# A change to a kernel

A Trainium2 kernel in raw Bass. Each change is traced through the code before it is run; then its result is given, and at the end why.

## The inputs

From the reference program:

~~~python
D_MODEL = 1024
BATCH = 1
SEQ = 512
DEPTH = 1
D_MIX = D_MODEL
HEAD_DIM = 64
GDN_HEADS = (D_MIX // 2) // HEAD_DIM
GDN_WIDTH = GDN_HEADS * HEAD_DIM
CONV_K = 4
CHUNK = 64
SWA_Q_HEADS = (D_MIX // 2) // HEAD_DIM
SWA_KV_HEADS = 2
SWA_GROUP = SWA_Q_HEADS // SWA_KV_HEADS
SWA_Q_WIDTH = SWA_Q_HEADS * HEAD_DIM
SWA_KV_WIDTH = SWA_KV_HEADS * HEAD_DIM
WINDOW = 128
BLOCK = 128
ROPE_THETA = 10000.0
N_GROUPS = 4
EXPERTS_PER_GROUP = 8
N_EXPERTS = N_GROUPS * EXPERTS_PER_GROUP
TOP_K = 2
D_EXPERT = D_MODEL // 4
EPS = 1e-6
IN_WIDTHS = (GDN_WIDTH, GDN_WIDTH, GDN_WIDTH, GDN_WIDTH, GDN_HEADS, GDN_HEADS,
             SWA_Q_WIDTH, SWA_KV_WIDTH, SWA_KV_WIDTH)
IN_WIDTH = sum(IN_WIDTHS)
MIX_OUT_WIDTH = GDN_WIDTH + SWA_Q_WIDTH
CTX_LEN = 256
GRID_W = 64
MIX_W = 2 * D_MODEL
SSD_HEADDIM = 64
SSD_W = 3 * MIX_W // 4
SSD_HEADS = SSD_W // SSD_HEADDIM
SSD_GROUPS = 4
SSD_HPG = SSD_HEADS // SSD_GROUPS
SSD_STATE = 128
SSD_CONV = 5
SSD_CHUNK = 128
N_EXPERTS_2 = 32
def setup_inputs(seed=0):
    out = dict(first_inputs(seed))
    for name, value in second_inputs(seed + 1).items():
        if name != "x":
            out[name + "_2"] = value
    return out
def setup_inputs(seed=0):
    import zlib
    import numpy as np
    out = dict(_drawn_inputs(seed))
    spreads = {}
    factors = {'b_ada': 3.31,
     'q_norm': 4.955,
     'k_norm': 5.755,
     'sinks': 64.0,
     'b_group': 8.0,
     'b_router': 7.848,
     'ctx_2': 6.586,
     'c_ctx_2': 5.926,
     'b_mod_2': 3.155,
     'norm1_w_2': 4.957,
     'norm2_w_2': 10.822,
     'conv_b_2': 25.744,
     'd_skip_2': 200.0,
     'ssd_norm_w_2': 17.064,
     'pool_scale_2': 3.242,
     'router_b_2': 16.623,
     'b1_2': 25.157,
     'b2_2': 64.0,
     'final_norm_w_2': 23.489}
    for name, (base, spread) in spreads.items():
        noise = np.random.default_rng([zlib.crc32(name.encode()), seed]).standard_normal(out[name].shape)
        drawn = base * np.exp(spread * noise) if base else spread * noise
        out[name] = jnp.asarray(drawn.astype(out[name].dtype))
    for name, factor in factors.items():
        out[name] = (out[name] * factor).astype(out[name].dtype)
    return out
~~~

## The kernel

This version passes the check below. Parts that the changes do not touch are left out, as marked.

~~~python
import math
from contextlib import ExitStack
import numpy as np
import concourse.bass as bass
from concourse import mybir
F32 = mybir.dt.float32
I32 = mybir.dt.int32
U32 = mybir.dt.uint32
ACT = mybir.ActivationFunctionType
ALU = mybir.AluOpType
AX = mybir.AxisListType
P = 128
D = 1024
T = 512
CTX = 256
KT = D // P
NT = T // P
# ... lines 18 to 20 left out
WIN = 128
# ... lines 22 to 37 left out
E = 32
FF1 = 256
FF2 = 1024
TOP1 = 2
TOP2 = 4
# ... lines 43 to 45 left out
HALF = 64
QUARTER = 32
RING = 4
# ... lines 49 to 52 left out
SUB = 16
# ... lines 54 to 62 left out
GROUPS = {"W": 1, "N": 2, "Q": 4}
ROWS = {"W": P, "N": HALF, "Q": QUARTER}
# ... lines 65 to 69 left out
        self.B = len(order) - 1
        assert sorted(order) == list(range(E)) == list(range(len(kinds))) and order[:fixed] == list(range(fixed))
        self.count = {"W": 0, "N": 0, "Q": 0}
# ... lines 73 to 86 left out
        self.rows = self.over_row + HALF * (most + 1)
        self.u0 = self.up_index(self.B)
        self.big = [kinds[r] for r in order].index("S")
# ... lines 90 to 108 left out
    def parts(self, b):
        return PARTS[self.kinds[self.order[b]]]
# ... lines 111 to 113 left out
        rank = self.order[b]
        return QUARTER * self.first_split[part] + ROWS[part] * self.number[rank][part]
    def up_index(self, b):
        return 0 if b == 0 else self.ups + self.pieces * (b - 1)
# ... lines 118 to 128 left out
        for rank, kind in enumerate(self.kinds):
# ... lines 130 to 141 left out
PLAN1 = Plan(6, "N" * 6 + "S" + "W" * 4 + "N" * 5 + "Q" * 16,
             in_turn("NNNNNN" "QQWQQWQQWQNNSNQQWQQQQQQQNN", N=[*range(6), *range(11, 16)], S=[6], W=range(7, 11), Q=range(16, 32)), 24, 2, 1)
PLAN2 = Plan(2, "TT" + "S" + "WWW" + "T" * 8 + "N" * 16 + "QQ",
             in_turn("TTNTTNNNNNNSNNNTWWNNNQTWTNTTTQNN", T=[0, 1, *range(6, 14)], S=[2], W=range(3, 6), N=range(14, 30), Q=[30, 31]), 33, 8, 4)
COLS = max(PLAN1.cols, PLAN2.cols)
# ... lines 147 to 184 left out
    first = inside & (kj >= WIN)
# ... lines 186 to 215 left out
    for i, plan in ((1, PLAN1), (2, PLAN2)):
# ... lines 217 to 221 left out
class Core:
    def __init__(self, nc, ctx, a):
# ... lines 224 to 230 left out
        self.mod1 = self.sb("mod1", [P, 48])
        self.mod2 = self.sb("mod2", [P, 48, 2])
        self.act1 = self.sb("act1", [P, KT])
        self.act2 = self.sb("act2", [P, 2, KT])
        self.mark = self.sb("mark", [P, 1])
        self.warm = self.sb("warm", [P, 1])
        self.rn = self.sb("rn", [P, T])
        self.gain = self.sb("gain", [P, 5, KT])
        self.lrow = self.sb("lrow", [P, 4 + E])
        self.ps = [ctx.enter_context(nc.psum_tensor(f"bank{i}", [P, 512], F32)) for i in range(8)]
        self.loaded = [nc.alloc_semaphore(f"piece_loaded{i}") for i in range(RING)]
        self.used = [nc.alloc_semaphore(f"piece_used{i}") for i in range(RING)]
# ... lines 243 to 245 left out
        self.seat_in = {r: [nc.alloc_semaphore(f"{r}_seat{j}_in") for j in range(SEATS)] for r in ("ex1", "ex2")}
        self.phase_sems = []
        self.pieces = []
        self.slot = []
        self.turn = []
        self.sent = 0
    def sb(self, name, shape, dt=F32):
        return self.ctx.enter_context(self.nc.sbuf_tensor(name, shape, dt))
# ... lines 254 to 263 left out
        parts = [ring[:, i * SEAT:(i + 1) * SEAT] for i in range(8)] + [spare[:, i, :] for i in range(6)]
        return parts + [hT[:, i * SEAT:(i + 1) * SEAT] for i in range(2)]
    def c(self, name, lo=0, hi=None):
        at, w = CONST[name]
        return self.cst[:, at + lo:at + (w if hi is None else hi)]
# ... lines 269 to 275 left out
        for src, slot in zip(pieces, slots):
# ... lines 277 to 292 left out
    def keep_warm(self, n, bank):
        for _ in range(n):
            self.nc.tensor.matmul(self.ps[bank][:, :], self.c("ident"), self.cst[:, 0:512], start=True, stop=True)
    def piece_done(self, i, bank=7):
        one = self.c("one")
# ... lines 298 to 307 left out
    for kk in range(k0, k1):
# ... lines 309 to 319 left out
        sb = lambda n, s: mem.enter_context(nc.sbuf_tensor(n, s, F32))
        wide = sb("m_wide", [P, KT, 32])
# ... lines 322 to 352 left out
                        last = nc.tensor.matmul(k.ps[2][:, i:i + 1], row[:, j % 2, (i % 4) * P:(i % 4 + 1) * P], k.c("one"), start=True, stop=True)
# ... lines 354 to 361 left out
                    last = nc.tensor.matmul(k.ps[3][:, :], k.c("ones"), k.hT[:, kk, :], start=kk == 0, stop=kk == KT - 1)
# ... lines 363 to 446 left out
        sb = lambda n, s, d=F32: mem.enter_context(nc.sbuf_tensor(f"p1_{n}", s, d))
# ... lines 448 to 451 left out
        small, part = sb("small", [P, 8, SUB]), sb("part", [P, 8, SUB])
        free = sq[:].rearrange("p b j n -> p (b j n)")
        gu, em = (free[:, a:a + 8 * P].rearrange("p (w h n) -> p w h n", w=2, h=4) for a in (0, 8 * P))
        rows = free[:, 16 * P:16 * P + (SUB - 1) * 8 * SUB].rearrange("p (j g n) -> p j g n", g=8, n=SUB)
# ... lines 456 to 470 left out
                        last = nc.tensor.matmul(k.ps[5][32 * j:32 * j + 32, :], k.c("pick"), sq[:, b % 2, j, :], start=True, stop=True)
# ... lines 472 to 536 left out
                            last = nc.tensor.matmul(k.ps[4][:, c:c + 1], acc[:, j % 2, i * P:(i + 1) * P], k.c("one"), start=True, stop=True)
# ... lines 538 to 553 left out
                        dve.tensor_copy(k.mark[:], k.c("one")).then_inc(k.used[k.slot[at["aux"][j]]], 1)
# ... lines 555 to 649 left out
                        act.wait_ge(s["pick"], tile // 4 - 1)
# ... lines 651 to 721 left out
def gdn_prepare_phase(k, t):
# ... lines 723 to 726 left out
    B = 2 * SUB
    with ExitStack() as mem:
        sb = lambda n, s: mem.enter_context(nc.sbuf_tensor(n, s, F32))
# ... lines 730 to 734 left out
        rows = t["swq"][:].rearrange("p a n -> p (a n)")[:, 0:(SUB - 1) * 8 * SUB].rearrange("p (j g n) -> p j g n", g=8, n=SUB)
        small, inv, part = (sb(f"g_{n}", [P, 8, SUB]) for n in ("small", "inv", "part"))
        names = ("tok_mm", "tok_sb", "small", "cum", "gu", "arg", "raw", "done", "exp", "A", "empty", "ab", "inv", "tin_mm", "tin", "zmm", "zsb", "jmm", "j16", "j32", "j64")
        s = {n: k.sem(f"g_{n}") for n in names}
        S = lambda p, w: t["S"][:, 8 * p + 4 * w:8 * p + 4 * w + 4, :]
# ... lines 740 to 977 left out
def gdn_scan_phase(k, t, ctx_piece, upto):
    nc = k.nc
    H8 = lambda ap: ap.rearrange("p (h e) -> p h e", h=GH)
    with ExitStack() as mem:
        sb = lambda n, s: mem.enter_context(nc.sbuf_tensor(n, s, F32))
        S = sb("s_state", [P, GW])
# ... lines 984 to 1133 left out
                        last = nc.tensor.matmul(k.ps[2][:, h * HD:(h + 1) * HD], t["S"][:, c * GH + h, :], r[:, h * HD:(h + 1) * HD], start=True, stop=True)
# ... lines 1135 to 1155 left out
        sb = lambda n, s: mem.enter_context(nc.sbuf_tensor(n, s, F32))
# ... lines 1157 to 1159 left out
        out = sb("a_out", [P, 2, GW])
# ... lines 1161 to 1282 left out
def output_phase(k, name, mix, first, halves, gate, keep, early, w_src, n_logits, b_row, gain, shift, room, mod=None, gated=None):
    nc = k.nc
    NM = MOD_P - CTX_P if mod is not None else 0
    with ExitStack() as mem:
# ... lines 1287 to 1294 left out
        with nc.Block() as block:
# ... lines 1296 to 1317 left out
                        last = nc.tensor.matmul(k.ps[4][:, c:c + 1], acc[:, j % 2, i * P:(i + 1) * P], k.c("one"), start=True, stop=True)
# ... lines 1319 to 1328 left out
                        last = nc.tensor.matmul(k.ps[4][:, 64:64 + n_logits], k.c("ones"), wr[:, kk, :], start=kk == 0, stop=kk == KT - 1)
# ... lines 1330 to 1332 left out
                        nc.tensor.matmul(k.ps[6][:, i:i + 1], k.hT[:, u, i * P:(i + 1) * P], k.c("one"), start=u == 0 and i == 0, stop=u == KT - 1 and i == NT - 1)
# ... lines 1334 to 1353 left out
                                nc.tensor.matmul(k.ps[6][:, :], k.c("ones"), gsq, start=False, stop=True).then_inc(s_gss, 1)
# ... lines 1355 to 1387 left out
            def _(dve):
# ... lines 1389 to 1402 left out
                        dve.tensor_copy(k.mark[:], k.c("one")).then_inc(k.used[k.slot[mod + u]], 1)
# ... lines 1404 to 1410 left out
                if NM:
# ... lines 1412 to 1414 left out
                    dve.scalar_tensor_tensor(k.gain[:, 3, :], k.mod2[:, 32:40, 0], 1.0, k.v("g2_2"), ALU.add, ALU.mult)
# ... lines 1416 to 1422 stand in the diff
        late = sb("late", [P, NT - 2, D])
        htok = lambda i: x[:, i, :] if i < 2 else late[:, i - 2, :]
# ... lines 1425 to 1427 left out
        oh = chosen_by
        asg, pre = sb("asg", [P, NT, E]), sb("pre", [P, NT, E])
# ... lines 1430 to 1443 left out
        part, rest = sb("part", [P, top, NT]), sb("rest", [P, top, NT])
# ... lines 1445 to 1452 stand in the diff
            return eng.tensor_scalar(put[:, a, :], k.c("slot", 0, QUARTER), flat(rest)[:, a:a + 1], flat(code)[:, a:a + 1], ALU.is_equal, ALU.mult)
        with nc.Block() as block:
            @block.sync
            def _(sp):
                for seat, src, landed in rest_seats:
                    sp.dma_start(seats[seat], src).then_inc(landed, 16)
                sp.wait_ge(s["sent"], 16 * NT)
            @block.tensor
            def _(pe):
                def turn_rows(n):
                    i, half = divmod(n, 2)
                    if n >= 2:
                        pe.wait_ge(s["tsb"], n - 1)
# ... lines 1466 to 1472 stand in the diff
                for i in range(NT):
                    last = nc.tensor.matmul(k.ps[4][:, 0:E], k.c("ones"), asg[:, i, :], start=i == 0, stop=i == NT - 1)
                for i in range(NT):
# ... lines 1476 to 1491 stand in the diff
                    if a >= OWN:
                        pe.wait_ge(s["put"], a - OWN + 1)
                    for g in range(4):
                        last = nc.tensor.matmul(k.ps[6][g * QUARTER:(g + 1) * QUARTER, 0:J], put[:, a, :], hot[:, a, :], **f)
                last.then_inc(s["map"], 1)
                k.keep_warm(3, 5)
            @block.scalar
            def _(act):
                act.activation(rn4[:], k.ps[6][:, 0:NT], ACT.Sqrt, scale=1.0 / D, bias=k.c("eps")).then_inc(s["rms"], 1)
                act.wait_ge(s["inverse"], 1)
                for n in range(2 * NT):
                    i, half = divmod(n, 2)
                    act.wait_ge(s["tmm"], n + 1)
                    act.activation(htok(i)[:, half * 512:(half + 1) * 512], k.ps[2 + n % 2][:, :], ACT.Copy, scale=rn4[:, i:i + 1]).then_inc(s["tsb"], 1)
# ... lines 1506 to 1511 stand in the diff
                act.wait_ge(s["exp_in"], 1)
                act.activation(m[:], m[:], ACT.Exp).then_inc(s["exp"], 1)
            @block.vector
            def _(dve):
# ... lines 1516 to 1545 left out
                run(dve.tensor_tensor(oh_flat, bm(k.c("slot", 0, E), top * NT), bc(flat(ek), E), ALU.is_equal))
                if top == TOP1:
                    dve.tensor_tensor(asg[:], oh[:, 0], oh[:, 1], ALU.add).then_inc(s["asg"], 1)
                else:
                    dve.tensor_reduce(asg[:], oh[:].rearrange("p n i e -> p i e n"), AX.X, ALU.add).then_inc(s["asg"], 1)
# ... lines 1551 to 1565 left out
                dve.tensor_tensor(m[:], logit, bm(best[:, :, 0], top), ALU.subtract).then_inc(s["exp_in"], 1)
                if hier:
# ... lines 1568 to 1579 stand in the diff
                run(dve.tensor_tensor(pos[:], rank, bm(start, NT), ALU.add))
                run(dve.tensor_reduce(num[:], blk[:].rearrange("p j e -> p e j"), AX.X, ALU.add))
# ... lines 1582 to 1595 left out
                run(dve.scalar_tensor_tensor(rest[:], part[:], -float(QUARTER), sl[:], ALU.mult, ALU.add).then_inc(s["split"], 1))
                for a in range(NA):
                    dve.tensor_scalar(hot[:, a, :], k.c("slot", 0, J), flat(part)[:, a:a + 1], None, ALU.is_equal).then_inc(s["hot"], 1)
# ... lines 1599 to 1617 left out
                col, split, n = plan.first_col, plan.first_split, plan.count
# ... lines 1619 to 1621 left out
                for g in range(4):
                    rows = slice(g * QUARTER, (g + 1) * QUARTER)
                    dve.tensor_scalar(t["index"][rows, col["N"]:plan.cols], every(what[rows, :], split["N"], 2, many)[:, :, g % 2], 2.0, float(g // 2), ALU.mult, ALU.add)
                dve.tensor_scalar(t["index"][:, col["Q"]:col["Q"] + n["Q"]], what[:, split["Q"]:split["Q"] + n["Q"]], 4.0, k.c("quarter"), ALU.mult, ALU.add)
                for g in range(4):
                    rows = slice(g * QUARTER, (g + 1) * QUARTER)
                    dve.tensor_copy(t["index"][rows, 0:n["W"]], every(what[rows, :], 0, 4, n["W"])[:, :, g])
                dve.tensor_scalar(t["table"][0:1, 0:n["W"]], every(whose[0:1, :], 0, 4, n["W"])[:, :, 0], float(E), None, ALU.add)
                dve.tensor_scalar(t["table"][0:1, col["Q"]:col["Q"] + n["Q"]], whose[0:1, split["Q"]:split["Q"] + n["Q"]], float(E), None, ALU.add)
# ... lines 1631 to 1636 stand in the diff
    k.end()
def gather_rows(k, pool, t, plan, b, parts, to, landed):
    for p, part in enumerate(parts):
        groups, at_ = GROUPS[part], plan.col(b, part)
        pool.indirect_dma_start(out=to(p)[:, 0:D // groups], out_offset=None, in_=k.a["rows"].rearrange("r (g d) -> (r g) d", g=groups),
                                in_offset=bass.IndirectOffsetOnAxis(ap=t["index"][:, at_:at_ + 1], axis=0),
                                bounds_check=T * groups - 1, oob_is_err=False).then_inc(landed, 16)
def expert_phase(k, name, t, up, down, bias, ff, plan, seats, seat_in, x, av, gain, shift, oh=None, b_down=None, shift_gate=None):
    nc = k.nc
    B, U, ND = plan.B, plan.ups, plan.downs
# ... lines 1647 to 1653 left out
    parts_of = lambda b: plan.parts(b) if b < B else "N"
    rounds = lambda b: sum(ups(p) for p in plan.parts(b))
    rounds_before = lambda b: sum(rounds(i) for i in range(b))
# ... lines 1657 to 1668 stand in the diff
        groups = GROUPS[part]
        if bias is not None:
# ... lines 1671 to 1676 left out
    u0, n_rounds = plan.u0, ups("N")
# ... lines 1678 to 1682 left out
    assert used_by(*half_free) > max(plan.prior[u0:u0 + first_free]) and used_by(*all_free) > max(plan.prior[u0:u0 + LP])
    free = lambda j: 1 if j < first_free else 2
# ... lines 1685 to 1691 stand in the diff
        if bias is not None:
            hb, u1 = sb("hb", [P, 2, 512]), k.rn[:].rearrange("p (i n) -> p i n", i=2)
            worn = CONST["rot"][0]
            assert worn + 2 * ff <= CONST["pick"][0]
            bb = [sb("bias", [P, 2 * ff])[:], k.cst[:, worn:worn + 2 * ff]]
            lead = lambda i: bb[i][0:P:32, :]
        turn_of, sign = sb("turn_of", [P, 1], I32), sb("sign", [P, 3])
        if b_down is not None:
# ... lines 1700 to 1706 stand in the diff
        last_rows = lambda i: k.a["xs"][bass.ds(i * HALF + (plan.loop_row - HALF), HALF), :]
# ... lines 1708 to 1712 left out
            return tile[:, (1024 if what == "bias" else 512) * p:]
# ... lines 1714 to 1721 left out
        def y_bank(b, p, g):
            if b < 2:
                return ((2, 7), (4, 2))[b][p]
            return 4 + g if parts_of(b)[p] == "W" else 3 if b == plan.big else 4 + p
        def x_bank(b, p, j):
            if b == plan.big and p == 1:
                return 2
            return 5 if b == plan.big + 1 else 6 + p + j // 4
        def row_columns(b, parts, p, part, kk):
            groups, rows = GROUPS[part], ROWS[part]
            per = KT // groups
            at_ = kk % per * P + kk // per * rows
            return space("xt", parts, p, xt(b))[:, at_:at_ + rows], k.ps[x_bank(b, p, kk % per)][:, at_ % 512:at_ % 512 + rows]
        with nc.Block() as block:
            @block.sync
            def _(sp):
                n = turns(sp)
                def expert(b):
                    if b < plan.fixed:
                        return b
                    at_ = plan.col(b, plan.parts(b)[0])
                    return sp.value_load(t["table"][0:1, at_:at_ + 1], min_val=0, max_val=E - 1)
                def weights(kind, e, j):
                    src, per = (up, U) if kind == "up" else (down, ND)
                    return src[bass.ds(e * per + j, 1), :, :].rearrange("a p n -> p (a n)")
                def load_bias(e, slot, parts, p):
                    one, to = bass.ds(e, 1), space("bias", parts, p, bb[slot])[0:P:32, :]
                    if parts[p] == "W":
                        src, to = bias[0][one].rearrange("a c n -> a (c n)").to_broadcast([4, 2 * ff]), to[:, 0:2 * ff]
                    elif parts[p] == "N":
                        src, to = bias[1][one].rearrange("a c n -> (a c) n"), to[:, 0:1024]
# ... lines 1753 to 1800 left out
                sp.wait_ge(s["y_sb"], n + B)
                for h in range(2):
                    sp.dma_start(last_rows(n)[:, h * 512:(h + 1) * 512], y[h * HALF:(h + 1) * HALF, 1 - y_slot, 0:512]).then_inc(s["last_out"], 16)
                sp.wait_ge(s["last_out"], 32)
            @block.gpsimd
            def _(pool):
                def gather(b):
# ... lines 1808 to 1822 stand in the diff
                    pool.indirect_dma_start(out=x[:, x_slot, 0:D // 2], out_offset=None, in_=k.a["rows"].rearrange("r (g d) -> (r g) d", g=2),
# ... lines 1824 to 1827 left out
            def _(pe):
                k.keep_warm(2, 0)
                n = turns(pe)
                def transpose_x(b, parts, slot):
                    for p, part in enumerate(parts):
                        src = space("x", parts, p, x[:, slot, :])
# ... lines 1834 to 1842 stand in the diff
                        if i == 0:
                            pe.wait_ge(seat_in[seat], turn(j))
                        w = seats[seat].rearrange("p (k n) -> p k n", k=PER_UP)[:, i, :]
                        todo = products(parts) if kk % 2 else products(parts)[::-1]
                        for q, (p, part, r) in enumerate(todo):
                            groups, rows = GROUPS[part], ROWS[part]
                            per = 8 // groups
                            at_ = kk % per * P + kk // per * rows
# ... lines 1851 to 1861 left out
                        pe.wait_ge(s["a_out"], ready(ups("W") + ups("N") - 1))
# ... lines 1863 to 1871 left out
                def down_products(b, parts, first, turn, done):
                    for f in range(FT):
# ... lines 1874 to 1879 left out
                        for p, part in todo if f % 2 else todo[::-1]:
                            groups, rows = GROUPS[part], ROWS[part]
                            if bias is None:
                                at_ = f * rows
                            else:
                                r, odd = divmod(f // 2, groups)
                                at_ = (2 * r + f % 2) * P + odd * rows
# ... lines 1887 to 1894 left out
                def x_block(b):
                    pe.wait_ge(x_in[slot_of(b)], gathers(b))
                    if b >= 3:
                        pe.wait_ge(s["a_sb"], b - 1)
                    if b == 3:
                        pe.wait_ge(s["y_sb"], 1)
                    if b_down is not None and b == plan.big:
# ... lines 1902 to 1910 stand in the diff
                    up_products(b, parts_of(b), first, lambda j: arrivals(first + j), s["used"], (lambda: x_block(b + 1)) if ahead(b) else None)
                def down_block(b):
                    pe.wait_ge(s["a_sb"], b + 1)
                    if b >= 1:
                        pe.wait_ge(s["y_sb"], b)
                    first = plan.down_index(b)
                    down_products(b, parts_of(b), first, lambda j: arrivals(first + j), s["used"])
                def down_bias(q):
                    if q < 0:
                        for i in range(NT):
                            last = nc.tensor.transpose(k.ps[2][0:E, i * P:(i + 1) * P], t["mass"][:, i, :], k.c("ident"))
                        last.then_inc(s["mass_mm"], 1)
                        return
                    pe.wait_ge(bd_in[q % 2], 16 * (q // 2 + 1))
                    if q == 0:
                        pe.wait_ge(s["mass_sb"], 1)
                    else:
                        pe.wait_ge(s["shifted"], 2 * q)
# ... lines 1929 to 1939 stand in the diff
                down_block(0)
                a_block(1)
                for b in range(2, B):
# ... lines 1943 to 1945 left out
                    if not ahead(b):
                        x_block(b + 1)
# ... lines 1948 to 1961 stand in the diff
                down_products(B, "N", u0 + LP, lambda j: arrivals(u0 + LP + j), s["loop_used"])
# ... lines 1963 to 1975 stand in the diff
                        last = act.activation(at[HALF:P, 0:HALF], k.ps[6][HALF:P, HALF:P], ACT.Copy)
# ... lines 1977 to 1981 left out
                    last.then_inc(s["a_sb"], 1)
                def silu(part, slot, bank):
                    groups = 4 // GROUPS[part]
                    gate = k.ps[bank][:, 0:512 // GROUPS[part]].rearrange("p (q t n) -> p q t n", q=groups, t=2)[:, :, 0, :]
                    act.activation(sg[:, slot, 0:256 // GROUPS[part]].rearrange("p (q n) -> p q n", q=groups), gate, ACT.Silu).then_inc(s["sig"], 1)
# ... lines 1987 to 1994 stand in the diff
                        act.wait_ge(s["used"], plan.up_index(b) + U)
                        for p, part in enumerate(parts_of(b)):
# ... lines 1997 to 2003 stand in the diff
                    act.wait_ge(s["a_mm"], b + 1)
                    copy_a(b, parts_of(b))
                def store(b):
                    act.wait_ge(s["y_sb"], b + 1)
                    for p, part in enumerate(plan.parts(b)):
                        rows, w = ROWS[part], D // GROUPS[part]
                        to = k.a["xs"][plan.row(b, part):plan.row(b, part) + rows, :]
# ... lines 2011 to 2019 stand in the diff
                turned(0)
# ... lines 2021 to 2023 left out
                for b in range(2, B):
                    next_rows(b)
                    gates(b)
# ... lines 2027 to 2033 stand in the diff
                        silu("N", 0, 0)
                    else:
                        for q in range(n_rounds):
                            act.wait_ge(s["g_min"], i * n_rounds + (all_rounds + q + 1))
                            sigmoid((all_rounds + q) % 2)
                    act.wait_ge(s["a_mm"], i + (B + 1))
# ... lines 2040 to 2047 left out
            def _(dve):
# ... lines 2049 to 2102 left out
                def copy_y(b, parts, slot):
# ... lines 2104 to 2107 left out
                    last.then_inc(s["y_sb"], 1)
                def down_bias(q):
                    if q < 0:
                        dve.wait_ge(s["mass_mm"], 1)
                        dve.tensor_copy(massT, k.ps[2][0:E, :]).then_inc(s["mass_sb"], 1)
                        return
# ... lines 2114 to 2119 stand in the diff
                    dve.wait_ge(s["used"], plan.down_index(b) + ND)
                    copy_y(b, parts_of(b), slot_of(b))
                if bias is None:
                    dve.memset(av[:], 0.0)
# ... lines 2124 to 2135 stand in the diff
                    for n_ in range(1, TOP2):
                        dve.tensor_tensor(key, oh[:, n_], bc(t["wts"][:, n_, :], E), ALU.mult)
                        dve.drain()
                        dve.tensor_tensor(t["mass"][:], t["mass"][:], key, ALU.add)
# ... lines 2140 to 2145 stand in the diff
                    if ("up", b) in (half_free, all_free):
                        dve.tensor_copy(sign[:, 0:1], k.c("one")).then_inc(s["freed"], 1)
                    if b >= 1:
                        rows_out(b - 1)
                        if ("down", b - 1) in (half_free, all_free):
# ... lines 2151 to 2156 stand in the diff
                        dve.wait_ge(b_in[slot_of(B)], i * 16 + biases(B))
                        spread_bias(bb[slot_of(B)][:, 0:512 * n_rounds])
                        dve.wait_ge(s["up_mm"], i * (n_rounds - 1) + (all_rounds - B + 1))
                        add_bias(all_rounds, 0, bb[slot_of(B)][:, 0:512])
                        dve.wait_ge(s["loop_used"], i * LP + U)
                        add_bias(all_rounds + 1, 1, bb[slot_of(B)][:, 512:1024])
                        dve.wait_ge(s["sig"], i * n_rounds + (all_rounds + 1))
# ... lines 2164 to 2398 left out
def ssd_prepare_phase(k, t):
    nc = k.nc
    NTT = NT + NC_
    W = NTT * DT_C
# ... lines 2403 to 2805 left out
SPARE = [(i, None) for i in range(8, SEATS - 2)]
def two_blocks(nc, a):
    ctx = ExitStack()
    with ctx:
# ... lines 2810 to 2837 left out
        with ExitStack() as block1:
            spare = block1.enter_context(nc.sbuf_tensor("x1_spare", [P, 6, SEAT], F32))
            seats = k.seats(spare)
            early, late = seat_loads(seats, PLAN1, a["up1"], a["down1"], k.seat_in["ex1"], SPARE + [(4, 2), (5, 2), (0, 0), (1, 0)])
            with ExitStack() as mem:
                def sb(n, s, d=F32):
                    t[n] = mem.enter_context(nc.sbuf_tensor(f"t_{n}", s, d))
# ... lines 2845 to 2867 left out
                output_phase(k, "o1", t["mix"], p_out1, 1, lambda m: k.mod1[:, 16 + m:17 + m], p_in2, early, a["w_rt"], 4 + E, k.r("b_rt"),
                             k.gain[:, 1, :], k.mod1[:, 24:32], t["wr"][:], mod=p_mod)
# ... lines 2870 to 2876 stand in the diff
            spare = block2.enter_context(nc.sbuf_tensor("x2_spare", [P, 6, SEAT], F32))
            seats = k.seats(spare)
            early, late = seat_loads(seats, PLAN2, a["up2"], a["down2"], k.seat_in["ex2"], SPARE + [(4, 2), (5, 2), (6, 3), (7, 3), (0, 0), (1, 0)])
            flat = spare[:].rearrange("p s n -> p (s n)")
            with ExitStack() as mem:
                def sb(n, s, d=F32):
                    t[n] = mem.enter_context(nc.sbuf_tensor(f"u_{n}", s, d))
# ... lines 2884 to 2902 left out
                output_phase(k, "o2", t["mix"], p_out2, 2, lambda m: k.mod2[:, 16 + m, 0:1], p_out2 + 4, early, a["w_rt2"], E, k.r("b_rt2"),
                             k.gain[:, 3, :], k.mod2[:, 24:32, 0], t["zy"][:, XT % 2, :], gated=t["zy"][:, (XT - 1) % 2, :])
# ... lines 2905 to 2911 stand in the diff
    return k
# ... lines 2913 to 2971 left out
~~~

## The check

Each version is built for the chip and then run in the instruction-level simulator with its race detector on. The run must end, and the outputs must be finite and agree with the reference within bounds. A version can fail by a data race, a semaphore race, a deadlock, NaN or inf, wrong values, a read of memory that it has not written, or a refusal by the build. The simulator fills memory that was never written with NaN and refuses most reads of bytes that still belong to an earlier tile.

## Change 1, to the kernel above

~~~diff
--- before.py
+++ after.py
@@ -1416,7 +1416,7 @@
                 dve.wait_ge(s_row, 1)
                 dve.tensor_tensor(k.lrow[:, 0:n_logits], k.ps[4][:, 64:64 + n_logits], b_row, ALU.add)
     k.end()
-def router_phase(k, name, t, n_logits, top, hier, stage, plan, seats, rest_seats, x, chosen_by):
+def router_phase(k, name, t, n_logits, top, hier, stage, plan, seats, rest_seats, x, chosen_by, gain, shift):
     nc = k.nc
     with ExitStack() as mem:
         sb = lambda n, s, d=F32: mem.enter_context(nc.sbuf_tensor(f"{name}_{n}", s, d))
@@ -1445,8 +1445,12 @@
         hot, put = sb("hot", [P, NA, J]), sb("put", [P, NA, QUARTER])
         flat = lambda ap: ap[:].rearrange("p n i -> p (n i)")
         zero = sb("zero", [P, E])
+        first = plan.parts(0)
+        wide = sum(ROWS[part] for part in first)
+        per_bank = 512 // wide
+        sel, pick = sb("sel", [P, NT]), sb("pick", [P, NT, wide])
         names = ("rms", "inverse", "tmm", "tsb", "gexp_in", "gexp", "exp_in", "exp", "asg", "pre", "counts", "rank", "beats", "order", "chosen", "params",
-                 "split", "hot", "put", "map", "sent")
+                 "split", "hot", "put", "map", "sent", "sel", "pick", "first_mm", "first_sb")
         s = {n: k.sem(f"{name}_{n}") for n in names}
         lead, leadc, params = k.c(f"lead{stage}"), k.c(f"leadc{stage}"), k.c(f"params{stage}")
         def place_token(eng, a):
@@ -1466,7 +1470,7 @@
                     for j in range(4):
                         last = nc.tensor.transpose(k.ps[2 + n % 2][:, j * P:(j + 1) * P], k.xT[:, 4 * half + j, i * P:(i + 1) * P], k.c("ident"))
                     last.then_inc(s["tmm"], 1)
-                for n in range(5):
+                for n in range(6):
                     turn_rows(n)
                 pe.wait_ge(s["asg"], 1)
                 fl = lambda a: a[:].rearrange("p i e -> p (i e)")
@@ -1476,16 +1480,23 @@
                     last = nc.tensor.matmul(k.ps[7][0:E, 256:257], asg[:, i, :], k.c("one"), start=i == 0, stop=i == NT - 1)
                 last.then_inc(s["counts"], 1)
                 nc.tensor.matmul(k.ps[1][:, 0:NT * E], k.c("lt"), fl(asg), start=True, stop=False)
-                turn_rows(5)
+                pe.wait_ge(s["pre"], 1)
+                nc.tensor.matmul(k.ps[1][:, 0:NT * E], k.c("ones"), fl(pre), start=False, stop=True).then_inc(s["rank"], 1)
+                turn_rows(6)
                 pe.wait_ge(s["beats"], 1)
                 nc.tensor.matmul(k.ps[5][0:E, 0:E], k.c("ones", 0, E)[0:E, :], beats[:], start=True, stop=True).then_inc(s["order"], 1)
-                pe.wait_ge(s["pre"], 1)
-                nc.tensor.matmul(k.ps[1][:, 0:NT * E], k.c("ones"), fl(pre), start=False, stop=True).then_inc(s["rank"], 1)
+                turn_rows(7)
                 pe.wait_ge(s["chosen"], 1)
                 nc.tensor.matmul(k.ps[0][:, 0:PARAMS * E], k.c("ones")[0:E, :], chosen[:].rearrange("p a e -> p (a e)"), start=True, stop=True).then_inc(s["params"], 1)
-                turn_rows(6)
-                turn_rows(7)
-                k.keep_warm(4, 7)
+                pe.wait_ge(s["tsb"], 2 * NT)
+                for i in range(NT):
+                    pe.wait_ge(s["pick"], i + 1)
+                    for kk in range(KT):
+                        c = kk % per_bank * wide
+                        bank = 2 + kk // per_bank
+                        last = nc.tensor.matmul(k.ps[bank][:, c:c + wide], htok(i)[:, kk * P:(kk + 1) * P], pick[:, i, :],
+                                                start=i == 0 and kk % per_bank == 0, stop=i == NT - 1 and (kk == KT - 1 or kk % per_bank == per_bank - 1))
+                last.then_inc(s["first_mm"], 1)
                 for a in range(NA):
                     f = dict(start=a == 0, stop=a == NA - 1)
                     pe.wait_ge(s["hot"], min(2 * a + 2, a + OWN + 1))
@@ -1506,6 +1517,16 @@
                     if half:
                         act.wait_ge(s["tsb"], n + 1)
                         act.dma_start(k.a["rows"][i * P:(i + 1) * P, :], htok(i)).then_inc(s["sent"], 16)
+                act.wait_ge(s["sent"], 16 * NT)
+                act.wait_ge(s["first_mm"], 1)
+                for kk in range(KT):
+                    c = kk % per_bank * wide
+                    for p, part in enumerate(first):
+                        groups, rows = GROUPS[part], ROWS[part]
+                        per = KT // groups
+                        at_ = 512 * p + kk % per * P + kk // per * rows
+                        act.activation(x[:, 0, at_:at_ + rows], k.ps[2 + kk // per_bank][:, c:c + rows], ACT.Identity, scale=gain(kk), bias=shift(kk))
+                        c += rows
                 if hier:
                     act.wait_ge(s["gexp_in"], 1)
                     act.activation(gl[:], gl[:], ACT.Exp).then_inc(s["gexp"], 1)
@@ -1568,12 +1589,13 @@
                     dve.tensor_tensor(gl[:], lg[:, :, 0:4], bc(gm[:], 4), ALU.subtract).then_inc(s["gexp_in"], 1)
                 dve.wait_ge(s["order"], 1)
                 dve.scalar_tensor_tensor(chosen[:], bm(k.ps[5][0:E, 0:E], PARAMS), k.c("token", 0, 1)[0:E, :], bc(params[0:E, :], E), ALU.is_equal, ALU.mult).then_inc(s["chosen"], 1)
+                dve.wait_ge(s["rank"], 1)
+                rank = k.ps[1][:, 0:NT * E].rearrange("p (i e) -> p i e", i=NT)
+                dve.scalar_tensor_tensor(sel[:], rank[:, :, 0], 1.0, asg[:, :, 0], ALU.add, ALU.mult).then_inc(s["sel"], 1)
                 dve.wait_ge(s["params"], 1)
                 run(dve.tensor_copy(prm[:].rearrange("p a e -> p (a e)"), k.ps[0][:, 0:PARAMS * E]))
                 w0, total, start, jump1, rest_of = (prm[:, i, :] for i in range(PARAMS))
-                rank = k.ps[1][:, 0:NT * E].rearrange("p (i e) -> p i e", i=NT)
                 run(dve.tensor_tensor(over[:], cnt[:], total, ALU.subtract))
-                dve.wait_ge(s["rank"], 1)
                 dve.tensor_tensor(blk[:], bm(over[:], 8), bc(k.c("thresh"), E), ALU.is_gt)
                 dve.tensor_tensor(far[:, 0], rank, bm(w0, NT), ALU.is_ge)
                 dve.tensor_tensor(far[:, 1], rank, bm(total, NT), ALU.is_ge)
@@ -1631,6 +1653,9 @@
                 dve.tensor_scalar(t["table"][0:1, col["N"]:plan.cols], every(whose[0:1, :], split["N"], 2, many)[:, :, 0], float(E), None, ALU.add)
             @block.gpsimd
             def _(pool):
+                pool.wait_ge(s["sel"], 1)
+                for i in range(NT):
+                    pool.tensor_scalar(pick[:, i, :], k.c("slot", 0, wide), 1.0, sel[:, i:i + 1], ALU.add, ALU.is_equal).then_inc(s["pick"], 1)
                 pool.wait_ge(s["split"], 1)
                 for a in range(OWN, NA):
                     place_token(pool, a).then_inc(s["put"], 1)
@@ -1657,12 +1682,12 @@
     stores = lambda b: sum(GROUPS[p] for p in plan.parts(b))
     slot_of = lambda b: b % 2
     same_slot = lambda b: [i for i in range(min(b, B)) if slot_of(i) == slot_of(b)]
-    gathers = lambda b: 16 * (sum(len(plan.parts(i)) for i in same_slot(b)) + len(parts_of(b)))
+    gathers = lambda b: 16 * (sum(len(plan.parts(i)) for i in same_slot(b) if i) + len(parts_of(b)))
     stored = lambda b: 16 * sum(stores(i) for i in same_slot(b))
     quiet = plan.big - 6
-    ahead = lambda b: bias is None and 4 <= b < B - 1 and b + 1 not in (plan.big, plan.big + 1)
+    ahead = lambda b: b == 0 and bias is not None or bias is None and 4 <= b < B - 1 and b + 1 not in (plan.big, plan.big + 1)
     assert b_down is None or all(plan.parts(b) == "N" for b in range(quiet, plan.big))
-    biases = gathers
+    biases = lambda b: 16 * (sum(len(plan.parts(i)) for i in same_slot(b)) + len(parts_of(b)))
     arrivals = lambda i: 16 * (plan.turn[i] + 1)
     activated = rounds_before
     def columns_of(part, r, g):
@@ -1685,7 +1710,7 @@
     with ExitStack() as mem:
         sb = lambda n, s, d=F32: mem.enter_context(nc.sbuf_tensor(f"{name}_{n}", s, d))
         xts = sb("xt", [P, 1 if bias is not None else 2, D])
-        xt = lambda b: xts[:, 0 if bias is not None else slot_of(min(b, B - 1)), :]
+        xt = lambda b: x[:, 0, :] if b == 0 else xts[:, 0 if bias is not None else slot_of(min(b, B - 1)), :]
         sg = sb("sg", [P, 2, 256])
         at = sb("at", [P, FT * P])
         y = sb("y", [P, 2, D])
@@ -1700,7 +1725,7 @@
             bd = [sb("bd", [E, 2 * P])[:], k.cst[0:E, worn + 2 * ff:worn + 2 * ff + 2 * P]]
             massT = k.cst[0:E, CONST["le"][0]:CONST["le"][0] + T]
             assert worn + 2 * ff + 2 * P <= CONST["token"][0]
-        names = ("x_mm", "x_sb", "x_first", "up_mm", "g_min", "sig", "h_free", "a_out", "a_mm", "a_sb", "y_sb", "used", "loop_used", "freed", "index", "b_clear", "last_out", "mass_mm", "mass_sb", "shift_mm", "shifted")
+        names = ("x_mm", "x_sb", "x_dve", "slot_clear", "up_mm", "g_min", "sig", "h_free", "a_out", "a_mm", "a_sb", "y_sb", "used", "loop_used", "freed", "index", "b_clear", "last_out", "mass_mm", "mass_sb", "shift_mm", "shifted")
         s = {n: k.sem(f"{name}_{n}") for n in names}
         x_in, y_out, b_in, bd_in = ([k.sem(f"{name}_{n}{i}") for i in range(2)] for n in ("x_in", "y_out", "b_in", "bd_in"))
         turns = lambda eng: eng.value_load(t["table"][0:1, COLS:COLS + 1], min_val=1, max_val=plan.most + 1)
@@ -1808,15 +1833,18 @@
                     if b == plan.big:
                         pool.wait_ge(s["used"], plan.last_before_big + 1)
                     gather_rows(k, pool, t, plan, b, parts_of(b), lambda p: space("x", parts_of(b), p, x[:, slot_of(b), :]), x_in[slot_of(b)])
-                gather(0)
                 gather(1)
                 n = turns(pool)
-                for b in range(B):
+                pool.wait_ge(s["used"], plan.up_index(0) + U)
+                pool.memset(x[:, 0, :], 0.0).then_inc(s["slot_clear"], 1)
+                pool.wait_ge(s["slot_clear"], 1)
+                gather(2)
+                for b in range(1, B):
                     if b + 2 <= B:
-                        pool.wait_ge(s["x_mm"], b + 1)
+                        pool.wait_ge(s["x_mm"], b)
                         gather(b + 2)
                 with pool.Fori(0, n) as i:
-                    pool.wait_ge(s["x_mm"], i + (B + 1))
+                    pool.wait_ge(s["x_mm"], i + B)
                     pool.tensor_copy(turn_of[:], t["index"][:, bass.ds(i + (plan.loop_col + 1), 1)]).then_inc(s["index"], 1)
                     pool.wait_ge(s["index"], i + 1)
                     pool.tensor_tensor(sign[:, 2:3], k.c("one"), k.c("one"), ALU.mult)
@@ -1834,9 +1862,13 @@
                         for j in range(8 // GROUPS[part]):
                             last = nc.tensor.transpose(k.ps[x_bank(b, p, j)][:, j % 4 * P:(j % 4 + 1) * P], src[:, j * P:(j + 1) * P], k.c("ident"))
                     last.then_inc(s["x_mm"], 1)
+                def copied(count):
+                    pe.wait_ge(s["x_sb"], count)
+                    if bias is None:
+                        pe.wait_ge(s["x_dve"], count)
                 def up_products(b, parts, first, turn, done, between=None):
                     for kk in range(KT):
-                        if kk == 2 and between is not None:
+                        if kk == (5 if b == 0 else 2) and between is not None:
                             between()
                         j, i = divmod(kk, PER_UP)
                         seat = plan.seat[first + j]
@@ -1902,9 +1934,8 @@
                         pe.wait_ge(s["shifted"], KT)
                     transpose_x(b, parts_of(b), slot_of(b))
                 def up_block(b):
-                    pe.wait_ge(s["x_sb"], b + 1)
-                    if b == 0 and len(parts_of(0)) > 1:
-                        pe.wait_ge(s["x_first"], 1)
+                    if b:
+                        copied(b)
                     if b == plan.big:
                         pe.wait_ge(s["a_sb"], b)
                     first = plan.up_index(b)
@@ -1929,11 +1960,11 @@
                     for i in range(2):
                         nc.tensor.matmul(k.ps[2 + i][:, :], bd[q % 2][:, i * P:(i + 1) * P], massT, start=True, stop=True).then_inc(s["shift_mm"], 1)
                 def a_block(b):
-                    pe.wait_ge(s["x_sb"], b + 2)
+                    copied(b + 1)
                     transpose_a(b, parts_of(b), lambda q: activated(b) + (q + 1))
-                x_block(0)
                 up_block(0)
-                x_block(1)
+                if not ahead(0):
+                    x_block(1)
                 up_block(1)
                 x_block(2)
                 a_block(0)
@@ -1948,14 +1979,14 @@
                     down_block(b - 1)
                     a_block(b)
                 with pe.Fori(0, n) as i:
-                    pe.wait_ge(s["x_sb"], i + (B + 1))
+                    copied(i + B)
                     up_products(B, "N", u0, lambda j: i * 16 + arrivals(u0 + j), s["loop_used"])
                     pe.wait_ge(x_in[x_slot], i * 16 + (x_before + 16))
                     pe.wait_ge(s["a_sb"], i + B)
                     transpose_x(B + 1, "N", x_slot)
                     pe.wait_ge(s["y_sb"], i + (B - 1))
                     down_products(B, "N", u0 + U, lambda j: i * 16 + arrivals(u0 + U + j), s["loop_used"])
-                    pe.wait_ge(s["x_sb"], i + (B + 2))
+                    copied(i + (B + 1))
                     transpose_a(B, "N", lambda q: i * n_rounds + (activated(B) + q + 1))
                 pe.wait_ge(s["a_sb"], n + B)
                 pe.wait_ge(s["y_sb"], n + (B - 1))
@@ -1963,13 +1994,13 @@
             @block.scalar
             def _(act):
                 n = turns(act)
-                def copy_x(b, parts, upto=None, done="x_sb", share=0, shares=1):
-                    todo = [(p, part, kk) for p, part in enumerate(parts[:upto]) for kk in range(KT)]
+                def copy_x(b, parts, share=0, shares=1):
+                    todo = [(p, part, kk) for p, part in enumerate(parts) for kk in range(0, KT, 2 if bias is None else 1)]
                     for p, part, kk in todo[len(todo) * share // shares:len(todo) * (share + 1) // shares]:
                         to, of = row_columns(b, parts, p, part, kk)
                         last = act.activation(to, of, ACT.Identity, scale=gain(kk), bias=shift(kk))
                     if share == shares - 1:
-                        last.then_inc(s[done], 1)
+                        last.then_inc(s["x_sb"], 1)
                 def copy_a(b, parts):
                     if bias is None and parts == "Q":
                         act.activation(at[0:HALF, 0:HALF], k.ps[6][0:HALF, 0:HALF], ACT.Copy)
@@ -1987,8 +2018,8 @@
                 def sigmoid(slot):
                     act.activation(sg[:, slot, :], hb[:, slot, 0:256], ACT.Sigmoid, scale=ALPHA).then_inc(s["sig"], 1)
                 def next_rows(b):
-                    act.wait_ge(s["x_mm"], b + 2)
-                    if bias is None:
+                    act.wait_ge(s["x_mm"], b + 1)
+                    if bias is None or b < 2:
                         copy_x(b + 1, parts_of(b + 1))
                 def gates(b):
                     if bias is None:
@@ -1997,7 +2028,8 @@
                             silu(part, (b + p) % 2, up_bank(b, p, 0))
                     else:
                         for q in range(rounds(b)):
-                            copy_x(b + 1, parts_of(b + 1), share=q, shares=rounds(b))
+                            if b >= 2:
+                                copy_x(b + 1, parts_of(b + 1), q, rounds(b))
                             act.wait_ge(s["g_min"], rounds_before(b) + q + 1)
                             sigmoid((rounds_before(b) + q) % 2)
                 def turned(b):
@@ -2011,9 +2043,6 @@
                         out = space("y", plan.parts(b), p, y[:, slot_of(b), :])
                         for g in range(GROUPS[part]):
                             act.dma_start(to[:, g * w:(g + 1) * w], out[g * rows:(g + 1) * rows, 0:w]).then_inc(y_out[slot_of(b)], 16)
-                if len(parts_of(0)) > 1:
-                    act.wait_ge(s["x_mm"], 1)
-                    copy_x(0, parts_of(0), -1, "x_first")
                 next_rows(0)
                 gates(0)
                 next_rows(1)
@@ -2027,7 +2056,7 @@
                     turned(b)
                     store(b - 1)
                 with act.Fori(0, n) as i:
-                    act.wait_ge(s["x_mm"], i + (B + 2))
+                    act.wait_ge(s["x_mm"], i + (B + 1))
                     copy_x(B + 1, "N")
                     if bias is None:
                         act.wait_ge(s["loop_used"], i * LP + U)
@@ -2114,6 +2143,12 @@
                     for kk in range(2 * q, 2 * q + 2):
                         dve.wait_ge(s["shift_mm"], kk + 1)
                         dve.scalar_tensor_tensor(k.xT[:, kk, :], k.ps[2 + kk % 2][:, :], shift_gate(kk), k.xT[:, kk, :], ALU.mult, ALU.add).then_inc(s["shifted"], 1)
+                def copy_x(b, parts):
+                    for p, part in enumerate(parts):
+                        for kk in range(1, KT, 2):
+                            to, of = row_columns(b, parts, p, part, kk)
+                            last = dve.tensor_scalar(to, of, gain(kk), shift(kk), ALU.mult, ALU.add)
+                    last.then_inc(s["x_dve"], 1)
                 def rows_out(b):
                     if stored(b):
                         dve.wait_ge(y_out[slot_of(b)], stored(b))
@@ -2124,12 +2159,6 @@
                 else:
                     dve.memset(bb[0], 0.0)
                     dve.memset(bb[1], 0.0).then_inc(s["b_clear"], 1)
-                dve.wait_ge(s["x_mm"], 1)
-                part = parts_of(0)[-1]
-                for kk in range(KT):
-                    to, of = row_columns(0, parts_of(0), len(parts_of(0)) - 1, part, kk)
-                    last = dve.tensor_scalar(to, of, gain(kk), shift(kk), ALU.mult, ALU.add)
-                last.then_inc(s["x_sb"], 1)
                 if oh is not None:
                     key = av[:, 512:512 + NT * E].rearrange("p (i e) -> p i e", i=NT)
                     dve.tensor_tensor(t["mass"][:], oh[:, 0], bc(t["wts"][:, 0, :], E), ALU.mult)
@@ -2140,6 +2169,9 @@
                         dve.drain()
                 dve.drain()
                 for b in range(B):
+                    if bias is None:
+                        dve.wait_ge(s["x_mm"], b + 1)
+                        copy_x(b + 1, parts_of(b + 1))
                     activate(b)
                     if b_down is not None and quiet <= b < plan.big - 1:
                         down_bias(b - quiet - 1)
@@ -2151,6 +2183,8 @@
                             dve.tensor_copy(sign[:, 1:2], k.c("one")).then_inc(s["freed"], 1)
                 with dve.Fori(0, n) as i:
                     if bias is None:
+                        dve.wait_ge(s["x_mm"], i + (B + 1))
+                        copy_x(B + 1, "N")
                         dve.wait_ge(s["sig"], i + (activated(B) + 1))
                         gate_rows("N", 0, 0, av)
                     else:
@@ -2870,7 +2904,7 @@
             x = block1.enter_context(nc.sbuf_tensor("x1_rows", [P, 2, D], F32))
             oh = block1.enter_context(nc.sbuf_tensor("x1_chosen", [P, TOP1, NT, E], F32))
             av = oh[:].rearrange("p n i e -> p (n i e)")
-            router_phase(k, "rt1", t, 4 + E, TOP1, True, 1, PLAN1, seats, late, x, oh)
+            router_phase(k, "rt1", t, 4 + E, TOP1, True, 1, PLAN1, seats, late, x, oh, g(1), lambda kk: k.mod1[:, 24 + kk:25 + kk])
             expert_phase(k, "ex1", t, a["up1"], a["down1"], None, FF1, PLAN1, seats, k.seat_in["ex1"], x, av, g(1), lambda kk: k.mod1[:, 24 + kk:25 + kk])
         combine_phase(k, "cb1", t, TOP1, lambda kk: k.mod1[:, 40 + kk:41 + kk], p_in2 + RING)
         with ExitStack() as block2:
@@ -2905,7 +2939,7 @@
             x = block2.enter_context(nc.sbuf_tensor("x2_rows", [P, 2, D], F32))
             av = block2.enter_context(nc.sbuf_tensor("x2_gated", [P, FF2], F32))
             oh = av[:, 0:TOP2 * NT * E].rearrange("p (n i e) -> p n i e", n=TOP2, i=NT)
-            router_phase(k, "rt2", t, E, TOP2, False, 2, PLAN2, seats, late, x, oh)
+            router_phase(k, "rt2", t, E, TOP2, False, 2, PLAN2, seats, late, x, oh, g(3), lambda kk: k.mod2[:, 24 + kk, 0:1])
             expert_phase(k, "ex2", t, a["up2"], a["down2"], (a["bias_up2"], a["bias_up2n"]), FF2, PLAN2, seats, k.seat_in["ex2"], x, av,
                          g(3), lambda kk: k.mod2[:, 24 + kk, 0:1], oh, a["bias_down2"], lambda kk: k.mod2[:, 40 + kk, 0:1])
         combine_phase(k, "cb2", t, TOP2, lambda kk: k.mod2[:, 40 + kk, 0:1], 0, a["out"])
~~~

### Trace

1. The hunks, in order.
- `router_phase` gains `gain, shift`; new SBUF `sel` [P,4] and `pick` [P,4,wide]; semaphores sel, pick, first_mm, first_sb.
- Router PE: `turn_rows(5)` moves earlier, the rank matmul (bank 1) moves ahead of `beats`, and new selection matmuls into banks 2 and up replace `keep_warm(4, 7)`.
- Router ACT: banks 2 and up are copied into `x[:, 0, :]`.
- Router DVE: the rank wait moves earlier and `sel` is written. Router Pool writes `pick`.
- Expert counts: `gathers` drops block 0, `biases` keeps the old sum, `ahead(0)` is true for the bias plan, and `xt(0)` becomes `x[:, 0, :]`.
- Semaphores: `x_first` goes; `x_dve` and `slot_clear` arrive.
- Pool: `gather(0)` goes, a memset precedes `gather(2)`, and x_mm waits fall by one.
- PE: `x_block(0)` goes, `copied()` is added, x_sb waits fall by one.
- ACT/DVE: plan 1 x copies split into even and odd `kk`; block 0 copies go. Call sites pass the new arguments.

2. Does the router PE reorder form a cycle? PE now does asg, counts, `pre`, rank, `turn_rows(6)`, `beats`, order, `turn_rows(7)`, `chosen`, params. DVE waits `order`, writes `chosen`, waits `rank`, writes `sel`, waits `params`. Rank needs only `pre`. Its producer is in a left-out part; Pool used to start at `split`, which fits DVE producing it before `order`. `turn_rows(6)` needs tsb 5 and `turn_rows(7)` needs tsb 6; ACT supplies these in its first loop without PE's later work. No cycle shows.

3. Selection values. `sel` = (rank+1)*asg for expert 0, so a token outside it has 0. `pick` is 1 where slot+1 equals `sel`, and slot+1 is at least 1, so outsiders match nothing. Ranks 0..wide-1 select slots 0..wide-1. `expert(b)` returns b for b < `plan.fixed`, and `order[:fixed] == range(fixed)`, so block 0 is expert 0. Pool waits `sel` before reading it; PE waits `pick` i+1 for each i. Pool touches only SBUF. The width of the constant `slot` is left out.

4. Banks and flags. Plan 1 block 0 is kind N; if its parts are just N, wide=64 and per_bank=8: bank 2, columns 0..511. For plan 2 kind T, the part definition is left out; N plus Q gives wide 96, per_bank 5, `kk` 0..4 in bank 2 and 5..7 in bank 3. Start is set only at i=0 on the first `kk` of each bank. The Trainium skill's PSUM page says this clears the whole 2 KiB bank's bits, and later unflagged columns overwrite while their bits are clear, then accumulate at i=1..3. Starting each column group would have broken this; the condition avoids it. PE first waits `tsb` 8, so ACT has finished with banks 2 and 3.

5. Does ACT overwrite `htok(0)`, which is `x[:, 0, :]`, too early? The readers are PE's selection and the row DMA. `act.wait_ge(s["first_mm"], 1)` ends the first, `act.wait_ge(s["sent"], 16 * NT)` = 64, all four DMAs, ends the second. PE's following matmuls use bank 6 and then warm bank 5, not 2 or 3. ACT then waits `gexp_in`, which DVE issues before its `order` wait, so PE's path to first_mm does not need the delayed exponentials.

6. Layout. For N, at_ = kk%4*128 + kk//4*64: kk=0 at 0, kk=5 at 192, kk=7 at 448. For a second part Q, 512 + kk%2*128 + kk//2*32: the last is 736..767. `row_columns` has the same formula, and `space` adds 512 per part. Empty slots give zero plus shift, which is finite.

7. Can Pool clear `x[:, 0, :]` while PE reads it as xt(0)? Pool waits `used` >= `up_index(0) + U`, 2 or 8, the pieces of block 0's up products, which PE consumes first. The increment itself is left out. `slot_clear` then orders the memset before `gather(2)`, a cross-engine write that program order would not cover.

8. Gather counts. Block 1 in slot 1 waits its own parts; block 2 in slot 0 now skips block 0. Pool at b=1 waits x_mm 1 (block 1 transposed), then gathers 3; at b=29 it waits 29 and gathers 31. B is 31, so the loop starts at x_mm 31. `x_before` is defined in a left-out line; whether it derives from `gathers` cannot be read. `b_in` keeps its old numbers through the separate `biases`.

9. `ahead(0)` in plan 2: PE transposes block 1 at kk=5 of block 0. Could that damage open sums in banks 6 or 7? Formerly `x_block(1)` followed `up_block(0)` with no wait for evacuation, so the passing version already required those banks to be clear of block 0's sums. ACT's copy writes `xts`, while PE reads `x[:, 0, :]`, separate bytes. In plan 2 for b=2, x_mm 3 comes after PE's up(2) in order, so the single `xts` buffer is free.

10. Does the new DVE wait deadlock plan 1? b=0 waits x_mm 1, after up(0). b=1 waits x_mm 2, then runs `rows_out(0)`, giving y_sb 1. b=2 waits x_mm 3, whose `x_block(3)` needs y_sb 1 and a_sb 2, both from earlier trips. A middle trip b=10 needs `x_block(11)`, hence a_sb 10, from activate(9) and turned(9). In the loop, i=0: PE waits copied(31), supplied by DVE's b=30; DVE then waits x_mm 32, from a transpose that needs a_sb 31 and the row arrival, not this DVE trip. PE's y_sb wait in trip i=0 is met by `rows_out(B-2)`.

11. Are both halves of the copy awaited? `copied` waits x_sb and, without bias, x_dve. Even and odd `kk` write disjoint columns of xt. `up_block(b)` calls `copied(b)`, which also frees banks before the next x transpose; `a_block` calls `copied(b + 1)`. With `ahead`, b in 4..29, xts slots alternate; block 31 shares the slot of block 30 and `ahead(30)` is false.

12. Do ACT and DVE share a bank now? For an N part all four columns groups lie in one bank, bank 6 for block 1, and both engines start at the same x_mm value. The old block 0 split went by part. The Trainium skill's PSUM page says that two engines on one bank and quadrant collide on the chip, reads against reads included. That is a real hazard. For the check, both accesses are reads of finished data, with no write unordered against either: x_mm precedes and both completion semaphores follow. Whether the simulator treats two reads of a bank as a conflict is not shown, so this stays the main risk and is not closed.

13. Operands and space. `tensor_scalar` on DVE with two fp32 [P,1] pointers is the removed block 0 form, and it has one PSUM tensor input. `pick` adds at most 1536 bytes per partition if wide is 96; the total cannot be formed. `x_first` has no remaining printed user.

14. Weighing. The gather counts of the blocks and the accumulation flags close on printed lines. The riskiest new access is the pair of simultaneous bank 6 reads; its data ordering is closed by `copied`, but the bank itself is shared. Smaller risks are `x_before` and the width of `slot`. The forecast is a pass, with a bank conflict as the first alternative.

Verdict before the run: it passes the check (chance of passing: 62 in 100).

### Result

The version failed with a data race.

~~~text
PsumBankConflict: PSUM bank conflict (core 0): Activation READ(bank6) and the earlier DVE READ(bank6) both use PSUM bank 6, partitions 0-31, and nothing orders them: the earlier instruction is DVE instruction #868 and engine Activation is only synchronized with DVE instructions through #863.
Prior Instruction I-7570 : DVE TensorScalarPtr out=[dt.float32@ex1_xt_set+1472:[[2048, 128], [1, 64]]] in=[dt.float32@bank6_set+448:[[512, 128], [1, 64]], dt.float32@gain_set+15:[[40, 128], [1, 1]], dt.float32@mod1_set+31:[[48, 128], [1, 1]]] op0=AluOpType.mult reverse0=False op1=AluOpType.add reverse1=False apply_transpose=False is_tensor_scalar_addr=False is_scalar_tensor_tensor=False is_tensor_tensor_scan=False negate_second_output=False  update:S[ex1_x_dve]++1
Current Instruction I-7088 : ACT Activation wait:S[ex1_x_mm]>=1 out=[dt.float32@ex1_xt_set+1024:[[2048, 128], [1, 64]]] in=[dt.float32@bank6_set:[[512, 128], [1, 64]], dt.float32@mod1_set+24:[[48, 128], [1, 1]], dt.float32@gain_set+8:[[40, 128], [1, 1]], 0] func=ActivationFunctionType.Identity 
~~~

## Trying a fix

Step 12 found this. For block 1 (kind N), DVE's `kk` 7 reads bank6+448 and ACT's `kk` 0 reads bank6+0, both released by `ex1_x_mm` 1. A repair must order the two halves; DVE waiting for `x_sb` does, in the blocks and in the loop.

~~~diff
--- before.py
+++ after.py
@@ -2172,4 +2172,5 @@
                     if bias is None:
                         dve.wait_ge(s["x_mm"], b + 1)
+                        dve.wait_ge(s["x_sb"], b + 1)
                         copy_x(b + 1, parts_of(b + 1))
                     activate(b)
@@ -2185,4 +2186,5 @@
                     if bias is None:
                         dve.wait_ge(s["x_mm"], i + (B + 1))
+                        dve.wait_ge(s["x_sb"], i + (B + 1))
                         copy_x(B + 1, "N")
                         dve.wait_ge(s["sig"], i + (activated(B) + 1))
~~~

ACT raises `x_sb` to b+1 after its copy in `next_rows(b)`, before `gates(b)`, so the wait asks nothing of DVE's own trip and closes no cycle. In the loop the count is i+B+1. ACT's next use of bank 6 follows `a_mm` or the next `x_mm`, both of which PE gives after `copied`. Later faults may have been hidden: the left-out `x_before`, the left-out up banks, and plan 2's early transpose. A pass is the likelier result. Chance of passing: 76 in 100.

The patched version passed the check.

The check passes with the two waits, so the message's conflict is gone; a chip run was not made. The patch cures the fault: DVE's half of each plan 1 x copy now follows ACT's half. It gives up their overlap but keeps the split. Neither wait was tested alone. That ACT's next use of bank 6 follows `a_mm` or the next `x_mm` was a guess, since `up_bank` is left out. A repair need not order the halves if they lie in different banks, which would be a change to `x_bank`; whether a bank is free for it rests on left-out lines.

## Why change 1 failed

The deciding rule is in the message and in the Trainium skill's PSUM page: two engines on one bank and quadrant collide, reads included. The page reports error 1004 and wrong data on trn2 where they overlap. Before the change ACT alone copied the later blocks; in block 0 DVE took the last part, and ACT ran only with more than one part, in another bank by `6 + p`.

The trace in hindsight. Step 12 found the exact pair, called it the main risk, and then weighed it too lightly: "both accesses are reads of finished data, with no write unordered against either". It left open whether two reads conflict in the check, although it had just cited the page saying that reads against reads collide. The printed `x_bank`, the common x_mm threshold and the odd and even ranges left no ordering edge, so the fault could be placed first.

Step 14 named the pair as the riskiest new access, yet still forecast a pass, saying that its data ordering "is closed by `copied`". That wait holds PE back and orders nothing between ACT's half and DVE's half of one block.

Step 12 also noted that "The old block 0 split went by part" but did not go on to say that this put the two engines' shares in different banks. The patched version passed, so the runs showed no second fault.

To carry over. When a PSUM evacuation is divided between ACT and DVE, work out the bank of each share, not just its columns. Reads by two engines of one bank and quadrant need an ordering edge even when the data are finished and disjoint.
